# A change to a kernel

A Trainium2 kernel in raw Bass for eight cores. Each change is traced through the code before it is run; then its result is given, and at the end why.

## The inputs

From the reference program:

~~~python
D_MODEL = 1024
BATCH = 8
SEQ = 2048
DEPTH = 4
DEC_BATCH = 128
DEC_SEQ = 4
PAST_LEN = 16384
PAGE_SIZE = 128
N_MIXERS = 2
N_CONV = (DEPTH + 1) // 2
N_POOL = DEPTH // 2
CONV_W = 3
POOL_WINDOWS = (2, 4, 8, 16)
N_POOL_GROUPS = len(POOL_WINDOWS)
POOL_GROUP = D_MODEL // N_POOL_GROUPS
POOL_HIST = max(POOL_WINDOWS) - 1
D_FF = 2816
N_NORMS = 6
EPS = 1e-6
kernel_name = "macaron_conv_pool_hybrid_step"
def setup_inputs(seed: int = 0) -> dict:
    key = jax.random.key(seed)
    ks = jax.random.split(key, 14)
    f32 = jnp.float32
    nrm = lambda k, shape, sc: jax.random.normal(k, shape, f32) * sc
    return {
        "x_prompt": nrm(ks[0], (BATCH, SEQ, D_MODEL), 1.0),
        "x_sample": nrm(ks[1], (DEC_BATCH, DEC_SEQ, D_MODEL), 1.0),
        "state_conv": nrm(ks[2], (N_CONV, DEC_BATCH, CONV_W - 1, D_MODEL), 1.0),
        "state_pool": nrm(ks[3], (N_POOL, DEC_BATCH, POOL_HIST, D_MODEL), 1.0),
        "norm_gains": 1.0 + nrm(ks[4], (DEPTH, N_NORMS, D_MODEL), 0.1),
        "ffn_w_gate": nrm(ks[5], (DEPTH, 2, D_MODEL, D_FF), D_MODEL ** -0.5),
        "ffn_w_up": nrm(ks[6], (DEPTH, 2, D_MODEL, D_FF), D_MODEL ** -0.5),
        "ffn_w_down": nrm(ks[7], (DEPTH, 2, D_FF, D_MODEL), D_FF ** -0.5),
        "conv_w_in": nrm(ks[8], (N_CONV, D_MODEL, 3 * D_MODEL), D_MODEL ** -0.5),
        "conv_kernel": nrm(ks[9], (N_CONV, CONV_W, D_MODEL), CONV_W ** -0.5),
        "conv_w_out": nrm(ks[10], (N_CONV, D_MODEL, D_MODEL), D_MODEL ** -0.5),
        "pool_w_group": nrm(ks[11], (N_POOL, N_POOL_GROUPS, POOL_GROUP, POOL_GROUP), POOL_GROUP ** -0.5),
        "pool_scale": 1.0 + nrm(ks[12], (N_POOL, D_MODEL), 0.1),
    }
~~~

## The kernel

This version passes the check below. Parts that the changes do not touch are left out, as marked.

~~~python
import heapq
import numpy as np
import concourse.bass as bass
import concourse.mybir as mybir
from concourse.bass_utils import run_bass_kernel_spmd
F32 = mybir.dt.float32
BF16 = mybir.dt.bfloat16
AF = mybir.ActivationFunctionType
ALU = mybir.AluOpType
AX = mybir.AxisListType
D = 1024
NCH = 8
NFC = 22
G0 = 16
NPR = 1024
NSS = 8
NTOK = 1056
TS = 352
NTILE = 3
NPASS = 2
PAD = 16
ACW = PAD + TS
EPS = 1e-6
# ... lines 24 to 32 stand in the diff
def c_act(n, sb=False):
    return 0.172 + 0.000833 * n + (0.022 if sb else 0.0)
# ... lines 35 to 41 stand in the diff
class Sched:
    def __init__(self, nc):
        self.nc = nc
        self.ops = []
        self.lastw = {}
        self.readers = {}
        self.sem = {n: nc.alloc_semaphore("s_" + n) for n in ("pe", "act", "dve", "pool")}
# ... lines 49 to 62 left out
    def op(self, eng, fns, cost, reads=(), writes=(), vts=(), prio=0, margin=0.0, dma=None, nbytes=0,
           tbl=None, final=False, wvt=False):
        o = Op()
        o.idx = len(self.ops)
        o.eng = eng
        o.fns = fns if isinstance(fns, list) else [fns]
        o.cost = cost
        o.prio = (prio, o.idx)
        o.margin = margin
        o.tbl = tbl
        o.final = final
        o.dma = (self.dma_sem(dma), nbytes) if dma else None
        deps = {}
        def dep(d, kind):
            if d is not None and d is not o:
                if deps.get(d.idx, "war") == "war":
                    deps[d.idx] = kind
        for r in reads:
            dep(self.lastw.get(r), "raw")
        for w in writes:
            dep(self.lastw.get(w), "waw")
            for q in self.readers.get(w, ()):
                dep(q, "war")
        for r in reads:
            self.readers.setdefault(r, []).append(o)
        for w in writes:
            self.lastw[w] = o
            self.readers[w] = []
        o.valloc = []
        o.vuse = list(vts)
        for v in vts:
            if not self.vt_ops[v]:
# ... lines 95 to 101 stand in the diff
        o.ndep = len(deps)
        for d in deps:
            self.ops[d].succ.append(o)
        o.ready = 0.0
        o.end = None
        o.bank = None
        self.ops.append(o)
# ... lines 109 to 121 left out
    def deadlines(self):
# ... lines 123 to 128 left out
        for o in reversed(self.glob):
            d = due.get(o.idx, t + 50.0)
            end = d + o.cost
            for q in o.succ:
                end = min(end, late[q.idx] - (0.0 if q.eng == o.eng else LAT[o.eng]) - q.margin)
            for i in self.after.get(o.idx, ()):
                end = min(end, late[i] - LAT[o.eng])
# ... lines 136 to 151 left out
    def run(self):
# ... lines 153 to 157 left out
        self.after = {}
# ... lines 159 to 182 left out
        while done < n:
            best = None
            for e in engs:
# ... lines 186 to 191 left out
                while a:
                    pr, i = a[0]
                    o = ops[i]
                    if o.valloc:
# ... lines 196 to 199 left out
                        st = max(free[e], max(banks[b]["t"] for b in bk))
                    else:
                        st = free[e]
# ... lines 203 to 235 left out
            st, e, i, ina = best
# ... lines 237 to 351 left out
    def emit(self, streams, finals):
# ... lines 353 to 355 left out
        class FirstWait:
# ... lines 357 to 359 left out
            def __getattr__(self, name):
# ... lines 361 to 363 left out
                def g(*a, **k):
                    ins = attr(*a, **k)
                    if self._pend is not None and hasattr(ins, "_wait_ge"):
                        s_, v_ = self._pend
                        self._pend = None
                        ins._wait_ge(s_, v_)
# ... lines 370 to 380 left out
        with nc.Block() as block:
# ... lines 382 to 394 left out
            def _(h):
                replay("sp", h)
                for s, v in finals.items():
                    h.wait_ge(sem(s), v)
def build_program():
    nc = bass.Bass("TRN2", target_bir_lowering=False)
    S = Sched(nc)
    TW = NCH * TS
    x_in = nc.dram_tensor("x_in", [NPASS, NTILE, 128, TW], F32, kind="ExternalInput").ap()
    sconv = nc.dram_tensor("sconv", [2, NPASS, 128, NCH * 16], F32, kind="ExternalInput").ap()
    spool = nc.dram_tensor("spool", [2, NPASS, 128, NCH * NSS * 19], F32, kind="ExternalInput").ap()
# ... lines 406 to 410 left out
    params_d = nc.dram_tensor("params", [128, 256], F32, kind="ExternalInput").ap()
    y_o = nc.dram_tensor("y_o", [NPASS, NTILE, 128, TW], F32, kind="ExternalOutput").ap()
    cs_p = nc.dram_tensor("cs_p", [2, 128, NCH * 2], F32, kind="ExternalOutput").ap()
    cs_s = nc.dram_tensor("cs_s", [2, NPASS, 128, NCH * 16], F32, kind="ExternalOutput").ap()
    ps_p = nc.dram_tensor("ps_p", [2, 128, NCH * PAD], F32, kind="ExternalOutput").ap()
    ps_s = nc.dram_tensor("ps_s", [2, NPASS, 128, NCH * NSS * 19], F32, kind="ExternalOutput").ap()
    sb = nc.alloc_sbuf_tensor
    x = [sb(f"x{t}", [128, NCH, TS], F32) for t in range(NTILE)]
    h = [sb(f"h{t}", [128, NCH, TS], BF16) for t in range(NTILE)]
    accb = [sb(f"acc{t}", [128, NCH, ACW], F32) for t in range(NTILE + 1)]
# ... lines 421 to 427 stand in the diff
        return f, w, [("h", t, c) if own else ("sqp", c) for c in range(NCH)]
# ... lines 429 to 435 stand in the diff
    tiny = sb("tiny", [128, 1], F32)
    invc = sb("invc", [128, 4, PAD], F32)
    chist = sb("chist", [128, NCH, 16], F32)
    csamp = sb("csamp", [128, NCH, 16], F32)
    convh = sb("convh", [128, 2, NCH, 2], F32)
    poolh = sb("poolh", [128, 2, NCH, PAD], F32)
    pinit = sb("pinit", [128, 4], F32)
    tmpf = sb("tmpf", [128, 2, PAD], F32)
    wins = sb("wins", [128, 2, 64], F32)
    SCR = 2368
    scr = sb("scr", [128, SCR], F32)
# ... lines 447 to 449 left out
    SPW = NCH * NSS * 19
    winb = [scr[:, SPW + i * 368:SPW + (i + 1) * 368] for i in range(3)]
    CONV_KEYS = [("z", i, k) for i in range(3) for k in ("h", "m", "s", "sh")] + [("tb", i) for i in range(3)]
    POOL_KEYS = ["S0", "S1"] + [("win", i) for i in range(3)]
    banks = [nc.alloc_psum_tensor(f"ps{i}", [128, 512], F32) for i in range(NBANK)]
    def B(v):
        return banks[S.vbank[v]]
# ... lines 457 to 463 stand in the diff
             writes=[("x", 0, c) for c in (2 * i, 2 * i + 1)], dma=f"xs{i}", nbytes=2 * TS * 512, prio=-3)
    S.op("dve", lambda v: v.memset(ones_bf[:], 1.0), 0.2, writes=["ones"])
    S.op("dve", lambda v: v.memset(epst[:], EPS), 0.1, writes=["eps"])
    S.op("dve", lambda v: v.memset(convh[:], 0.0), 0.1, writes=[("convh", 0), ("convh", 1)])
    S.op("dve", lambda v: v.memset(poolh[:], 0.0), 0.3, writes=[("poolh", 0), ("poolh", 1)])
    for g in range(4):
        w = 2 << g
        S.op("pool", lambda v, g=g, w=w: v.memset(invc[:, g, :], 1.0 / w), 0.1, writes=[("invc", g)], prio=-3)
        for i in range(min(w - 1, 15)):
            S.op("pool", lambda v, g=g, i=i: v.memset(invc[:, g, i:i + 1], 1.0 / (i + 1)), 0.1, writes=[("invc", g)], prio=-3)
    gv = params[:, 0:192].rearrange("p (l n c) -> p l n c", l=NLAYER, n=6)
    for n in (1, 5):
# ... lines 476 to 484 stand in the diff
        st["ru"] = (u0 + n) % RG
        k = min(n, RG - u0)
        for i, u, k in ((0, u0, k), (k, 0, n - k)):
            if k:
                S.op("pool", lambda g_, i=i, u=u, k=k: g_.dma_start(out=ring[:, u:u + k, :].rearrange("p a b -> p (a b)"),
                                                                    in_=src[:, i * 256:(i + k) * 256]),
                     0.55, reads=st["behind"], writes=[("ru", u + a) for a in range(k)], dma=f"ring{st['ld'] % 28}", nbytes=k * 65536, prio=-1)
                st["ld"] += 1
# ... lines 493 to 496 left out
    def rk(units, b0, b1):
        return [("ru", u) for u in units[b0 // 2:(b1 + 1) // 2]]
    def role(a, new):
        ks = {"acc": [("acc", a, c) for c in range(NCH)] + [("ah", a)], "g0": [("g0", a, jj) for jj in range(G0)],
              "gc": [("gc", a, u, c) for u in range(2) for c in range(NCH)]}
        S.claim(ks[new], [k for r in ks if r != new for k in ks[r]])
    def piece(n, f, reads, v, vts):
        for b0 in range(0, n, PIECE):
            b1 = min(n, b0 + PIECE)
            def fo(pe, b0=b0, b1=b1):
                for b in range(b0, b1):
                    mm = f(pe, b, b == 0, b == n - 1)
# ... lines 509 to 520 stand in the diff
        def ones_mm(src, lo, hi, first, last, ks):
            def f(pe):
                for c in range(lo, hi):
                    mm = pe.matmul(B(v)[:, 0:TS], lhsT=ones_bf[:], rhs=src[:, c, :], start=(first and c == lo), stop=(last and c == hi - 1))
                return mm
            S.op("pe", f, (hi - lo) * MM, reads=["ones"] + ks, vts=[v], prio=P_STAT, margin=0.6)
        def add(dst, i0, i1, n, reads, writes):
            S.op("dve", lambda v_: v_.tensor_tensor(out=dst, in0=room[:, i0:i0 + n, :], in1=room[:, i1:i1 + n, :], op=ALU.add),
                 c_dve(n * TS), reads=reads, writes=writes, prio=P_CH, margin=0.1)
        if m == 8:
            for c0 in range(0, NCH, step):
                cs = list(range(c0, c0 + step))
# ... lines 533 to 539 stand in the diff
            add(room[:, 0:2, :], 0, 2, 2, fk(0, 4), fk(0, 2))
            srcs(range(4, 6), room[:, 2:4, :], [fk(2, 3), fk(3, 4)])
            add(room[:, 0:2, :], 0, 2, 2, fk(0, 4), fk(0, 2))
            srcs(range(6, 8), room[:, 2:4, :], [fk(2, 3), fk(3, 4)])
            if m == 2:
                add(sqs[q][:], 0, 2, 2, fk(0, 4), qk)
            else:
                add(room[:, 0:2, :], 0, 2, 2, fk(0, 4), fk(0, 2))
                add(sqs[q][:, 0:1, :], 0, 1, 1, fk(0, 2), qk)
            ones_mm(sqs[q], 0, m, True, True, qk)
        stat_finish(t, v)
    def sq_wide(t, src, key, off):
        def s(cs, out, oks):
            c0, n = cs[0], len(cs)
            S.op("act", lambda a: a.activation(out=out[:, 0:n, :], in_=src[:, c0:c0 + n, off:off + TS], func=AF.Square),
                 c_act(n * TS, True), reads=[(key, t, c) for c in cs], writes=sum(oks[0:n], []), prio=P_CH, margin=0.1)
        return s
    def bank_out(t, dc, v, gain, out, oks, sqscale=None, fin=False):
# ... lines 558 to 564 stand in the diff
        S.op("act", lambda a: a.activation(out=accb[a_][:, dc, PAD:ACW], in_=B(v)[:, 0:TS], func=AF.Copy, scale=params[:, gain:gain + 1]),
# ... lines 566 to 584 stand in the diff
        for hf in range(2):
            o = 4 * hf
            ak = [("acc", a_, o + i) for i in range(4)]
            xk = [("x", t, o + i) for i in range(4)]
            S.op("dve", lambda v, o=o: v.tensor_tensor(out=A[:, o:o + 4, PAD:ACW], in0=A[:, o:o + 4, PAD:ACW], in1=r4, op=ALU.mult),
                 c_dve(4 * TS), reads=ak + [("rr", b)], writes=ak, prio=P_CH, margin=0.1)
            S.op("dve", lambda v, o=o: v.tensor_tensor(out=x[t][:, o:o + 4, :], in0=x[t][:, o:o + 4, :],
# ... lines 592 to 598 stand in the diff
        for o, n in ((0, 3), (3, 3), (6, 2)):
            rn = bass.AP(rr[b][:].tensor, rr[b][:].offset, [list(rr[b][:].ap[0]), [0, n], [1, TS]])
            ak = [("acc", a_, o + i) for i in range(n)]
            xk = [("x", t, o + i) for i in range(n)]
            S.op("dve", lambda v, o=o, n=n, rn=rn: v.tensor_tensor(out=A[:, o:o + n, PAD:ACW], in0=A[:, o:o + n, PAD:ACW], in1=rn, op=ALU.mult),
                 c_dve(n * TS), reads=ak + [("rr", b)] + order, writes=ak, prio=P_CH)
            S.op("dve", lambda v, o=o, n=n: v.tensor_tensor(out=x[t][:, o:o + n, :], in0=x[t][:, o:o + n, :], in1=A[:, o:o + n, PAD:ACW], op=ALU.add),
                 c_dve(n * TS), reads=ak + xk, writes=xk, prio=P_CH)
            order = xk
            S.op("sp", lambda e, o=o, n=n: e.dma_start(out=y_o[p, t][:, o * TS:(o + n) * TS],
                                                       in_=x[t][:, o:o + n, :].rearrange("p a b -> p (a b)")), 0.06,
                 reads=xk, dma=f"yl{o}", nbytes=n * TS * 512, final=True)
    later = []
    def gview(t, u, jj):
        a_ = cur[t]
        if jj < G0:
            return accw[a_][:, jj * TS:(jj + 1) * TS], ("g0", a_, jj)
        return gt[u][:, jj - G0, :], ("g", u, jj - G0)
    def ffn_ab(t, u, jj, slot, k1=False):
        q = st["q"] % 3
        st["q"] += 1
        va, vb = S.vt(), S.vt()
        for v, o in ((va, 0), (vb, 8)):
            def fa(pe, v=v, o=o):
                for k in range(NCH):
                    mm = pe.matmul(B(v)[:, 0:TS], lhsT=blk(slot, o + k), rhs=h[t][:, k, :],
                                   start=(k == 0), stop=(k == NCH - 1))
                return mm
            if k1:
# ... lines 628 to 634 stand in the diff
             c_act(TS), writes=[("sa", q)], vts=[va], prio=P_EV, tbl="silu")
        gv_, gk = gview(t, u, jj)
        S.op("dve", lambda v_: v_.tensor_tensor(out=gv_, in0=B(vb)[:, 0:TS], in1=sa[q][:], op=ALU.mult),
             c_dve(TS), reads=[("sa", q)], writes=[gk], vts=[vb], prio=P_EV)
    def ffn_down(t, u, gains, wds, m, fin):
        gs = [gview(t, u, jj) for jj in range(NFC)]
        cur[t], cur[NTILE] = cur[NTILE], cur[t]
        role(cur[t], "acc")
        def half(cs, out, oks):
            for i, dc in enumerate(cs):
                v = S.vt()
                def f1(pe, b, s_, e_, v=v, dc=dc):
                    return pe.matmul(B(v)[:, 0:TS], lhsT=blk(wds[dc], b), rhs=gs[b][0], start=s_, stop=e_)
                piece(NFC, f1, lambda b0, b1, dc=dc: [g[1] for g in gs[b0:b1]] + rk(wds[dc], b0, b1), v, [v])
                bank_out(t, dc, v, gains + dc, out[:, i, :], oks[i], fin=fin)
        norm_stats(t, half, m, step=1 if fin else 4)
# ... lines 651 to 653 left out
    NWARM = 34
    def first_half():
        S.op("act", lambda a: a.activation(out=tiny[:], in_=epst[:], func=AF.Ln), 0.2, reads=["eps"], writes=["tiny"], prio=-3, tbl="lnexp")
        wv = S.vt()
        for i in range(NWARM):
            def wf(pe):
                for _ in range(4):
# ... lines 661 to 671 stand in the diff
                ffn_ab(0, 0, k, slots[k], k == 0)
            if k >= LEAD:
                ffn_ab(1, 0, k - LEAD, slots[k - LEAD], k == LEAD)
        for jj in range(G0):
            ffn_ab(2, 0, jj, slots[jj])
    def ffn(f, finish, m, first=False, extra=None):
        l, n = f // 2, 1 + 4 * (f % 2)
        if first:
            first_half()
            st["ord"] = 1
        else:
            slots = [load_ab(f, jj) for jj in range(G0)]
# ... lines 684 to 690 stand in the diff
        wds = [load_w(wd[f, dc], NFC // 2) for dc in range(NCH)]
        if extra is not None:
            extra()
        for t in range(NTILE):
            u = st["u"] % 2
            st["u"] += 1
            for jj in range(G0, NFC):
                ffn_ab(t, u, jj, slots[jj - G0])
            fin = f == 2 * NLAYER - 1 and m(t) == 8
            if fin:
                S.op("act", lambda a: a.activation(out=tiny[:], in_=epst[:], func=AF.Ln), 0.2, reads=["eps", ("sa", (st["q"] - 1) % 3)],
                     writes=["tiny"], prio=P_EV, tbl="lnexp")
            ffn_down(t, u, gcol(l, n, 0), wds, m(t), fin)
            while later:
                later.pop(0)()
            finish(t)
    def s6(ap):
        return ap.rearrange("p (s k) -> p s k", k=6)
    def s4(ap):
        return ap.rearrange("p (s k) -> p s k", k=4)
    def conv_tile(j, p, t, slots, wos, finish):
        last = p == NPASS - 1
        kcol = lambda k, c: 192 + (j * 3 + k) * 8 + c
        u = st["u"] % 2
        st["u"] += 1
        smp = t == NTILE - 1
        npr = NPR - 2 * TS if smp else TS
        W = npr + (48 if smp else 0)
        sp_ = cur[NTILE]
        def gc(c):
            return accw[sp_][:, (u * NCH + c) * TS:(u * NCH + c + 1) * TS]
        for c in range(NCH):
            iz = st["z"] % 3
            st["z"] += 1
            q = st["q"] % 3
            st["q"] += 1
# ... lines 727 to 744 left out
            if smp:
# ... lines 746 to 748 left out
                S.op("pool", lambda g_, z=z, c=c, npr=npr: g_.tensor_copy(
                    out=s6(z[:, 2 + npr:2 + npr + 48])[:, :, 0:2], in_=chist[:, c, :].rearrange("p (s k) -> p s k", k=2)),
                    0.2, reads=["chist"], writes=[("z", iz, "sh")], prio=P_EV)
                S.op("pool", lambda g_, z=z, c=c, npr=npr: g_.tensor_copy(
                    out=csamp[:, c, :].rearrange("p (s k) -> p s k", k=2), in_=s6(z[:, 2 + npr:2 + npr + 48])[:, :, 4:6]),
                    0.2, reads=zk, writes=[("csamp", c)], prio=P_EV)
            S.op("pool", lambda g_, z=z, c=c, npr=npr: g_.tensor_copy(out=convh[:, j, c, :], in_=z[:, npr:npr + 2]), 0.2,
                 reads=zk, writes=[("convh", j, c)], prio=P_EV)
            k0, k1, k2 = kcol(0, c), kcol(1, c), kcol(2, c)
            S.op("act", lambda a, z=z, t_=t_, W=W, k0=k0: a.activation(out=t_[:, 0:W], in_=z[:, 0:W], func=AF.Copy,
                                                                    scale=params[:, k0:k0 + 1]), c_act(W, True) + 0.09,
                 reads=zk + ["params"], writes=[("tb", iz)], prio=P_EV)
            for kk, off in ((k1, 1), (k2, 2)):
                S.op("dve", lambda v_, z=z, t_=t_, W=W, kk=kk, off=off: v_.scalar_tensor_tensor(
                    out=t_[:, 0:W], in0=z[:, off:off + W], scalar=params[:, kk:kk + 1], in1=t_[:, 0:W],
                    op0=ALU.mult, op1=ALU.add), c_dve(W), reads=zk + [("tb", iz)], writes=[("tb", iz)], prio=P_EV)
            S.op("dve", lambda v_, t_=t_, vb=vb, npr=npr, u=u, c=c: v_.tensor_tensor(
                out=gc(c)[:, 0:npr], in0=B(vb)[:, 0:npr], in1=t_[:, 0:npr], op=ALU.mult), c_dve(npr),
                reads=[("tb", iz)], writes=[("gc", sp_, u, c)], vts=[vb], prio=P_EV)
            if smp:
                S.op("dve", lambda v_, t_=t_, vb=vb, npr=npr, u=u, c=c: v_.tensor_tensor(
                    out=s4(gc(c)[:, npr:TS]), in0=s4(B(vb)[:, npr:TS]), in1=s6(t_[:, npr + 2:npr + 50])[:, :, 0:4], op=ALU.mult),
                    0.2, reads=[("tb", iz)], writes=[("gc", sp_, u, c)], vts=[vb], prio=P_EV)
        if smp:
            S.op("sp", lambda e: e.dma_start(out=cs_s[j, p], in_=csamp[:].rearrange("p a b -> p (a b)")), 0.06,
                 reads=[("csamp", c) for c in range(NCH)], dma="cs_s", nbytes=65536, final=True)
            if last:
                S.op("sp", lambda e: e.dma_start(out=cs_p[j], in_=convh[:, j].rearrange("p a b -> p (a b)")), 0.06,
                     reads=[("convh", j, c) for c in range(NCH)], dma="cs_p", nbytes=8192, final=True)
        def half(cs, out, oks):
            for i, dc in enumerate(cs):
                v = S.vt()
                def fw(pe, v=v, dc=dc):
                    for cc in range(NCH):
                        mm = pe.matmul(B(v)[:, 0:TS], lhsT=blk(wos[dc], cc), rhs=gc(cc),
                                       start=(cc == 0), stop=(cc == NCH - 1))
                    return mm
                gk = [("gc", sp_, u, cc) for cc in range(NCH)]
                S.op("pe", fw, NCH * MM, reads=gk + rk(wos[dc], 0, 8), vts=[v])
                bank_out(t, dc, v, gcol(2 * j, 3, dc), out[:, i, :], oks[i])
        norm_stats(t, half, M1)
        finish(t)
    def conv_mixer(l, p, finish):
# ... lines 792 to 798 stand in the diff
        role(cur[NTILE], "gc")
        for t in range(NTILE):
            conv_tile(j, p, t, slots, wos, finish)
    def pool_prep(l, p):
        j = l // 2
        S.claim(POOL_KEYS, CONV_KEYS)
        S.op("sp", lambda e: e.dma_start(out=scr[:, 0:SPW], in_=spool[j, p]), 0.06,
             writes=["S0", "S1"],
             dma="spool", nbytes=SPW * 512)
    def pool_tile(l, p, t, wpool, finish):
        j = l // 2
        last = p == NPASS - 1
        smp = t == NTILE - 1
        npr = NPR - 2 * TS if smp else TS
        a_ = cur[t]
        A = accb[a_]
        Sv = scr[:, 0:SPW].rearrange("p (a b) -> p a b", b=19)
        S.op("act", lambda a: a.activation(out=A[:, :, 0:PAD], in_=poolh[:, j], func=AF.Copy), 0.35,
             reads=[("poolh", j)], writes=[("ah", a_)], prio=P_CH)
        S.op("act", lambda a: a.activation(out=poolh[:, j], in_=A[:, :, npr:npr + PAD], func=AF.Copy), 0.35,
             reads=[("acc", a_, c) for c in range(NCH)], writes=[("poolh", j)], prio=P_CH)
        if smp:
            S.op("act", lambda a: a.activation(
                out=scr[:, 0:SPW].rearrange("p (c s k) -> p c s k", c=NCH, k=19)[:, :, :, 15:19],
                in_=A[:, :, PAD + npr:ACW].rearrange("p c (s k) -> p c s k", k=4), func=AF.Copy),
                 0.5, reads=[("acc", a_, c) for c in range(NCH)] + ["S0"], writes=["S1"], prio=P_CH)
            S.op("sp", lambda e: e.dma_start(out=ps_s[j, p], in_=scr[:, 0:SPW]), 0.06, reads=["S0", "S1"], dma="ps_s",
                 nbytes=SPW * 512, final=True)
            if last:
                S.op("sp", lambda e: e.dma_start(out=ps_p[j], in_=poolh[:, j].rearrange("p a b -> p (a b)")), 0.06,
                     reads=[("poolh", j)], dma="ps_p", nbytes=65536, final=True)
        for g in range(4):
            w = 2 << g
            if g >= 2:
                S.op("dve", lambda v_, g=g, w=w: v_.tensor_reduce(out=pinit[:, 2 * g - 4:2 * g - 2], in_=A[:, 2 * g:2 * g + 2, PAD - w:PAD],
# ... lines 834 to 847 stand in the diff
                    w2 = winb[k2_]
                    S.op("pool", lambda v_, w2=w2, c=c: v_.tensor_tensor(out=w2[:, 0:npr + 2], in0=A[:, c, PAD - 2:PAD + npr],
                                                                         in1=A[:, c, PAD - 3:PAD - 1 + npr], op=ALU.add),
                         c_pool(npr), reads=uk, writes=[("win", k2_)], prio=P_CH)
                    S.op("pool", lambda v_, w2=w2, win=win: v_.tensor_tensor(out=win[:, 0:npr], in0=w2[:, 2:2 + npr],
                                                                             in1=w2[:, 0:npr], op=ALU.add),
                         c_pool(npr), reads=[("win", k2_)], writes=[("win", k)], prio=P_CH)
                else:
# ... lines 856 to 862 stand in the diff
                    out=h[t][:, c, o0:npr], in0=win[:, o0:npr], scalar=1.0 / w, in1=A[:, c, PAD + o0:PAD + npr],
                    op0=ALU.mult, op1=ALU.subtract), c_dve(npr), reads=uk + [("win", k)], writes=[("h", t, c)],
                    prio=P_CH, margin=0.1)
                if first:
                    S.op("dve", lambda v_, win=win, g=g, c=c: v_.tensor_tensor(out=tmpf[:, c % 2, :], in0=win[:, 0:PAD], in1=invc[:, g, :], op=ALU.mult),
                         0.2, reads=[("win", k), ("invc", g)], writes=[("tmpf", c % 2)], prio=P_CH)
                    S.op("dve", lambda v_, c=c: v_.tensor_tensor(out=h[t][:, c, 0:PAD], in0=tmpf[:, c % 2, :], in1=A[:, c, PAD:2 * PAD], op=ALU.subtract),
                         0.2, reads=[("tmpf", c % 2)] + uk, writes=[("h", t, c)], prio=P_CH)
            if smp:
                a0 = scr[:, g * 2 * NSS * 19:(g + 1) * 2 * NSS * 19]
                S.op("dve", lambda v_, g=g, w=w, a0=a0: v_.tensor_reduce(
                    out=wins[:, g % 2, :].rearrange("p (a b) -> p a b", b=4), in_=win_view(a0, w), axis=AX.X, op=ALU.add),
# ... lines 875 to 880 stand in the diff
                        reads=[("wins", g % 2), "S0", "S1"], writes=[("h", t, c)], prio=P_CH)
        def half(cs, out, oks):
            for i, dc in enumerate(cs):
                v = S.vt()
                g = dc // 2
                def fp(pe, v=v, dc=dc, g=g):
                    for cc in range(2):
                        o_ = (g * 2 + cc) * 2 + dc % 2
                        mm = pe.matmul(B(v)[:, 0:TS], lhsT=blk(wpool, o_), rhs=h[t][:, 2 * g + cc, :], start=(cc == 0), stop=(cc == 1))
# ... lines 890 to 897 stand in the diff
        return bass.AP(base.tensor, base.offset, [list(base.ap[0]), [19, 2 * NSS], [1, 4], [1, w]])
    def load_x(p, t, eng, parts, behind=(), prio=-2):
        n = NCH // parts
        for i in range(parts):
            S.op(eng, lambda e, i=i: e.dma_start(out=x[t][:, n * i:n * i + n, :].rearrange("p a b -> p (a b)"),
                                                 in_=x_in[p, t][:, n * i * TS:(i + 1) * n * TS]), 0.55 if eng == "pool" else 0.06, reads=behind,
                 writes=[("x", t, c) for c in range(n * i, n * i + n)], dma=f"x{eng}{t}{i}", nbytes=n * TS * 512, prio=(prio if behind else -1) if eng == "pool" else 0)
    def store_y(p, t):
        for hf in range(2):
            S.op("sp", lambda e, hf=hf: e.dma_start(out=y_o[p, t][:, hf * 4 * TS:(hf + 1) * 4 * TS],
                                                    in_=x[t][:, 4 * hf:4 * hf + 4, :].rearrange("p a b -> p (a b)")), 0.06,
                 reads=[("x", t, c) for c in range(4 * hf, 4 * hf + 4)], dma=f"y{t}{hf}", nbytes=4 * TS * 512, final=True)
    for p in range(NPASS):
        for l in range(NLAYER):
            conv = l % 2 == 0
            if not conv:
                pool_prep(l, p)
# ... lines 915 to 926 stand in the diff
                    return
                postnorm(t)
                if l + 1 < NLAYER:
                    prenorm(l + 1, 0, t, M1)
                else:
                    store_y(p, t)
# ... lines 933 to 939 stand in the diff
                conv_mixer(l, p, fin2)
            last = p == NPASS - 1 and l == NLAYER - 1
            ffn(2 * l + 1, fin3, lambda t, last=last: 8 if last and t == NTILE - 1 else M1)
    S.plan(PLAN)
    S.finish()
    nc._sched = S
# ... lines 946 to 966 left out
def make_inputs(x_prompt, x_sample, state_conv, state_pool, norm_gains, ffn_w_gate, ffn_w_up, ffn_w_down,
# ... lines 968 to 971 left out
    shared["params"] = build_params(f(norm_gains), f(conv_kernel), f(pool_scale))
    in_maps = []
    for i in range(N_CORES):
        xin = np.empty((NPASS, NTILE, 128, NCH, TS), np.float32)
        sc = np.empty((2, NPASS, 128, NCH, NSS, 2), np.float32)
        sp = np.zeros((2, NPASS, 128, NCH, NSS, 19), np.float32)
        for p in range(NPASS):
            b0 = i * 16 + p * NSS
            tok = np.concatenate([x_prompt[i, p * NPR:(p + 1) * NPR], x_sample[b0:b0 + NSS].reshape(NSS * 4, D)], 0)
# ... lines 981 to 1014 left out
~~~

## The check

Each version is built for the chip and then run in the instruction-level simulator with its race detector on. The run must end, and the outputs must be finite and agree with the reference within bounds. A version can fail by a data race, a semaphore race, a deadlock, NaN or inf, wrong values, a read of memory that it has not written, or a refusal by the build. The simulator fills memory that was never written with NaN and refuses most reads of bytes that still belong to an earlier tile.

## Change 1, to the kernel above

~~~diff
--- before.py
+++ after.py
@@ -24,9 +24,12 @@
 N_CORES = 8
 PLAN = 4
 PIECE = 11
-M1, MP1, MP2, MP3, MP4 = 1, 8, 8, 8, 1
+M1 = 1
+MP = ((1, 8, 1), (1, 8, 1), (1, 8, 8), (1, 1, 8))
+WIDE = ((0, 1, 0), (0, 0, 0))
+COPY = (1, 0, 0)
 NLAYER = 4
-RG = 150
+RG = 149
 NBANK = 8
 LAT = {"pe": 0.22, "act": 0.10, "dve": 0.10, "pool": 0.12, "sp": 0.05}
 MM = 0.1490
@@ -35,7 +38,7 @@
 def c_dve(n):
     return 0.150 + 0.001042 * n
 def c_pool(n):
-    return 0.190 + 0.00217 * n
+    return 0.200 + 0.0023 * n
 class Op:
     __slots__ = ("eng", "fns", "cost", "prio", "deps", "succ", "ndep", "ready", "end", "dma", "valloc",
                  "vuse", "bank", "margin", "tbl", "tok", "final", "idx", "clock", "deps0", "key")
@@ -95,7 +98,8 @@
                 o.valloc.append(v)
             else:
                 for q in self.vt_ops[v]:
-                    dep(q, "raw" if q.eng == "pe" or wvt else "war")
+                    if wvt or q.eng == "pe" or q.eng != eng:
+                        dep(q, "raw" if q.eng == "pe" or wvt else "war")
             self.vt_ops[v].append(o)
         o.deps = deps
         o.succ = []
@@ -421,7 +425,7 @@
     accw = [a[:].rearrange("p a b -> p (a b)").bitcast(BF16) for a in accb]
     cur = list(range(NTILE)) + [NTILE]
     sqp = sb("sqp", [128, 4, TS], F32)
-    sqs = [sb(f"sqs{i}", [128, 2, TS], BF16) for i in range(2)]
+    sqs = [sb(f"sqs{i}", [128, 1, TS], BF16) for i in range(3)]
     def sq_room(t, own):
         f = h[t][:].rearrange("p a b -> p (a b)").bitcast(F32).rearrange("p (a b) -> p a b", b=TS) if own else sqp[:]
         w = h[t][:] if own else sqp[:].rearrange("p a b -> p (a b)").bitcast(BF16).rearrange("p (a b) -> p a b", b=TS)
@@ -429,7 +433,7 @@
     gt = [sb(f"gt{i}", [128, NFC - G0, TS], BF16) for i in range(2)]
     ring = sb("ring", [128, RG, 256], BF16)
     sa = [sb(f"sa{i}", [128, TS], F32) for i in range(3)]
-    rr = [sb(f"rr{i}", [128, TS], F32) for i in range(2)]
+    rr = [sb(f"rr{i}", [128, TS], F32) for i in range(NTILE)]
     params = sb("params_sb", [128, 272], F32)
     ones_bf = sb("ones_bf", [128, 128], BF16)
     epst = sb("epst", [128, 1], F32)
@@ -457,7 +461,7 @@
     def gcol(l, n, c):
         return (l * 6 + n) * 8 + c
     P_STAT, P_EV, P_CH = -2, 0, 1
-    S.op("sp", lambda e: e.dma_start(out=params[:, 0:256], in_=params_d), 0.43, writes=["params0"], dma="params", nbytes=131072)
+    S.op("sp", lambda e: e.dma_start(out=params[:, 0:256], in_=params_d), 0.43, writes=["params0"], dma="params", nbytes=131072, prio=-4)
     for i in range(4):
         S.op("sp", lambda e, i=i: e.dma_start(out=x[0][:, 2 * i:2 * i + 2, :].rearrange("p a b -> p (a b)"),
                                               in_=x_in[0, 0][:, 2 * i * TS:(2 * i + 2) * TS]), 0.43,
@@ -476,9 +480,11 @@
         S.op("dve", lambda v, n=n: v.tensor_scalar(out=gv[:, :, n, :], in0=gv[:, :, n, :], scalar1=0.5, scalar2=None, op0=ALU.mult),
              0.2, reads=["params0"], writes=["params"])
     for j in range(2):
+        S.op("dve", lambda v, j=j: v.tensor_scalar(out=params[:, 240 + j * 8:242 + j * 8], in0=params[:, 240 + j * 8:242 + j * 8], scalar1=0.5,
+                                                   scalar2=None, op0=ALU.mult), 0.1, reads=["params0"], writes=["params"])
         S.op("dve", lambda v, j=j: v.tensor_tensor(out=params[:, 256 + j * 8:264 + j * 8], in0=params[:, 240 + j * 8:248 + j * 8],
-                                                   in1=gv[:, 2 * j + 1, 3, :], op=ALU.mult), 0.2, reads=["params0"], writes=["params"])
-    st = {"ru": 0, "ld": 0, "q": 0, "u": 0, "z": 0, "w": 0, "sqs": 0, "behind": [("x", 0, 2)], "ord": 1}
+                                                   in1=gv[:, 2 * j + 1, 3, :], op=ALU.mult), 0.2, reads=["params", "params0"], writes=["params"])
+    st = {"ru": 0, "ld": 0, "q": 0, "u": 0, "z": 0, "w": 0, "sqs": 0, "behind": [("invc", g) for g in range(4)], "ord": 1}
     def load_w(src, n):
         u0 = st["ru"]
         units = [(u0 + i) % RG for i in range(n)]
@@ -509,12 +515,12 @@
                 return mm
             S.op("pe", fo, (b1 - b0) * MM, reads=reads(b0, b1), vts=[v])
     def stat_finish(t, v):
-        b = t % 2
+        b = t
         S.op("act", [lambda a: a.activation(out=B(v)[:, 0:TS], in_=B(v)[:, 0:TS], func=AF.Ln, scale=1.0 / D, bias=epst[:, 0:1]),
                      lambda a: a.activation(out=rr[b][:], in_=B(v)[:, 0:TS], func=AF.Exp, scale=-0.5)],
              2 * c_act(TS) + 0.15, reads=["eps"], writes=[("rr", b)], vts=[v], prio=P_CH, margin=0.2, tbl="lnexp", wvt=True)
     def norm_stats(t, srcs, m, own=True, step=4):
-        b = t % 2
+        b = t
         v = S.vt(stat=True)
         room, room8, keys = sq_room(t, own)
         fk = lambda lo, hi: keys[2 * lo:2 * hi]
@@ -533,7 +539,7 @@
                 srcs(cs, room8[:, c0:c0 + step, :], [[keys[c]] for c in cs])
                 ones_mm(room8, c0, c0 + step, c0 == 0, c0 + step == NCH, [keys[c] for c in cs])
         else:
-            q = st["sqs"] % 2
+            q = st["sqs"] % 3
             st["sqs"] += 1
             qk = [("sqs", q)]
             srcs(range(4), room, [fk(i, i + 1) for i in range(4)])
@@ -558,7 +564,8 @@
         sc = dict(scale=params[:, sqscale:sqscale + 1]) if sqscale is not None else {}
         a_ = cur[t]
         if fin:
-            S.op("act", lambda a: a.activation(out=out, in_=B(v)[:, 0:TS], func=AF.Square), c_act(TS), writes=oks, vts=[v], prio=P_EV)
+            S.op("act", lambda a: a.activation(out=out, in_=B(v)[:, 0:TS], func=AF.Square, **sc), c_act(TS) + (0.09 if sc else 0.0),
+                 reads=["params"] if sc else [], writes=oks, vts=[v], prio=P_EV)
             S.op("dve", lambda d: d.tensor_scalar(out=accb[a_][:, dc, PAD:ACW], in0=B(v)[:, 0:TS], scalar1=params[:, gain:gain + 1], scalar2=None,
                                                   op0=ALU.mult), c_dve(TS), reads=["params"], writes=[("acc", a_, dc)], vts=[v], prio=P_EV)
             return
@@ -566,19 +573,31 @@
              c_act(TS) + 0.09, reads=["params"], writes=[("acc", a_, dc)], vts=[v], prio=P_EV)
         S.op("act", lambda a: a.activation(out=out, in_=B(v)[:, 0:TS], func=AF.Square, **sc),
              c_act(TS) + (0.09 if sc else 0.0), reads=["params"], writes=oks, vts=[v], prio=P_EV)
-    def prenorm(l, n, t, m, to_u=False, step=4):
-        b = t % 2
+    def prenorm(l, n, t, m, to_u=False, step=4, wide=False):
+        b = t
         norm_stats(t, sq_wide(t, x[t], "x", 0), m, step=step)
         a_ = cur[t]
+        if wide:
+            for c in range(NCH):
+                g = gcol(l, n, c)
+                S.op("act", lambda a, c=c, g=g: a.activation(out=accb[a_][:, c, PAD:ACW], in_=x[t][:, c, :], func=AF.Copy, scale=params[:, g:g + 1]),
+                     c_act(TS, True) + 0.07, reads=["params", ("x", t, c)], writes=[("acc", a_, c)], prio=P_CH, margin=0.1)
+            r4 = bass.AP(rr[b][:].tensor, rr[b][:].offset, [list(rr[b][:].ap[0]), [0, 4], [1, TS]])
+            for o in (0, 4):
+                dst = accb[a_][:, o:o + 4, PAD:ACW] if to_u else h[t][:, o:o + 4, :]
+                S.op("dve", lambda v, o=o, dst=dst: v.tensor_tensor(out=dst, in0=accb[a_][:, o:o + 4, PAD:ACW], in1=r4, op=ALU.mult),
+                     c_dve(4 * TS), reads=[("acc", a_, c) for c in range(o, o + 4)] + [("rr", b)],
+                     writes=[("acc", a_, c) if to_u else ("h", t, c) for c in range(o, o + 4)], prio=P_CH, margin=0.1)
+            return
         for c in range(NCH):
             g = gcol(l, n, c)
             dst = accb[a_][:, c, PAD:ACW] if to_u else h[t][:, c, :]
             S.op("dve", lambda v, c=c, g=g, dst=dst: v.scalar_tensor_tensor(
                 out=dst, in0=x[t][:, c, :], scalar=params[:, g:g + 1], in1=rr[b][:], op0=ALU.mult, op1=ALU.mult),
-                c_dve(TS) + 0.02, reads=[("x", t, c), ("rr", b), "params"], writes=[("acc", a_, c) if to_u else ("h", t, c)],
+                c_dve(TS) + (0.18 if to_u else 0.06), reads=[("x", t, c), ("rr", b), "params"], writes=[("acc", a_, c) if to_u else ("h", t, c)],
                 prio=P_CH, margin=0.1)
     def postnorm(t):
-        b = t % 2
+        b = t
         a_ = cur[t]
         A = accb[a_]
         r4 = bass.AP(rr[b][:].tensor, rr[b][:].offset, [list(rr[b][:].ap[0]), [0, 4], [1, TS]])
@@ -592,7 +611,7 @@
                                                        in1=A[:, o:o + 4, PAD:ACW], op=ALU.add),
                  c_dve(4 * TS), reads=ak + xk, writes=xk, prio=P_CH, margin=0.1)
     def last_out(p, t):
-        b = t % 2
+        b = t
         a_ = cur[t]
         A = accb[a_]
         order = []
@@ -628,7 +647,7 @@
                 for k in range(NCH):
                     S.op("pe", lambda pe, v=v, o=o, k=k: pe.matmul(B(v)[:, 0:TS], lhsT=blk(slot, o + k), rhs=h[t][:, k, :],
                                                                    start=(k == 0), stop=(k == NCH - 1)),
-                         MM, reads=[("h", t, k)] + rk(slot, o + k, o + k + 1), vts=[v])
+                         MM, reads=[("h", t, k)] + rk(slot, o + k, o + k + 1), writes=["main_order"] if st["ord"] else [], vts=[v])
                 continue
             S.op("pe", fa, NCH * MM, reads=[("h", t, k) for k in range(NCH)] + rk(slot, o, o + 8), writes=["main_order"] if st["ord"] else [], vts=[v])
         S.op("act", lambda a: a.activation(out=sa[q][:], in_=B(va)[:, 0:TS], func=AF.Silu),
@@ -661,11 +680,11 @@
                     mm = pe.matmul(B(wv)[:, 0:128], lhsT=ones_bf[:], rhs=ones_bf[:], start=True, stop=True)
                 return mm
             S.op("pe", wf, 0.36, reads=["ones"], vts=[wv], prio=20)
-        load_x(0, 1, "pool", 4, [("x", 0, 2)])
+        load_x(0, 1, "pool", 2, st["behind"])
         slots = [load_w(wab[0, 0][:, 0:1024], 4) + load_w(wab[0, 0][:, 1024:2048], 4)] + [load_ab(0, jj) for jj in range(1, G0)]
-        load_x(0, 2, "pool", 2, [("x", 0, 2)], -1)
+        load_x(0, 2, "pool", 2, st["behind"], -1)
         prenorm(0, 0, 0, 8, step=2)
-        prenorm(0, 0, 1, 8, step=2)
+        prenorm(0, 0, 1, 8, step=4)
         prenorm(0, 0, 2, M1)
         for k in range(G0 + LEAD):
             if k < G0:
@@ -684,7 +703,7 @@
             for t in range(NTILE):
                 role(cur[t], "g0")
                 for jj in range(G0):
-                    ffn_ab(t, 0, jj, slots[jj])
+                    ffn_ab(t, 0, jj, slots[jj], jj == 0 and f % 2 == 1)
                 while later:
                     later.pop(0)()
         slots = [load_ab(f, jj) for jj in range(G0, NFC)]
@@ -792,7 +811,7 @@
         j = l // 2
         last = p == NPASS - 1
         S.claim(CONV_KEYS, POOL_KEYS)
-        S.op("sp", lambda e: e.dma_start(out=chist[:].rearrange("p a b -> p (a b)"), in_=sconv[j, p]), 0.06,
+        S.op("sp", lambda e: e.dma_start(out=chist[:].rearrange("p a b -> p (a b)"), in_=sconv[j, p]), 0.06, reads=[("x", 1, 7)] if p == j == 0 else [],
              writes=["chist"], dma="chist", nbytes=65536)
         slots = [load_w(wci[j, c], 12) for c in range(NCH)]
         wos = [load_w(wco[j, dc], 4) for dc in range(NCH)]
@@ -834,14 +853,20 @@
                                                                  axis=AX.X, op=ALU.add), 0.2,
                      reads=[("ah", a_)], writes=[("pinit", g)], prio=P_CH)
             for c in (2 * g, 2 * g + 1):
-                k = st["w"] % 3
-                st["w"] += 1
-                win = winb[k]
+                if g:
+                    k = st["w"] % 3
+                    st["w"] += 1
+                    win = winb[k]
                 uk = [("acc", a_, c), ("ah", a_)]
                 if g == 0:
-                    S.op("pool", lambda v_, win=win, c=c: v_.tensor_tensor(out=win[:, 0:npr], in0=A[:, c, PAD:PAD + npr],
-                                                                           in1=A[:, c, PAD - 1:PAD - 1 + npr], op=ALU.add),
-                         c_pool(npr), reads=uk, writes=[("win", k)], prio=P_CH)
+                    S.op("pool", lambda v_, c=c: v_.tensor_tensor(out=h[t][:, c, 0:npr], in0=A[:, c, PAD - 1:PAD - 1 + npr],
+                                                                  in1=A[:, c, PAD:PAD + npr], op=ALU.subtract),
+                         c_pool(npr), reads=uk, writes=[("h", t, c)], prio=P_CH)
+                    if p == 0 and t == 0:
+                        S.op("pool", lambda v_, c=c: v_.tensor_tensor(out=h[t][:, c, 0:1], in0=A[:, c, PAD:PAD + 1],
+                                                                      in1=A[:, c, PAD:PAD + 1], op=ALU.subtract),
+                             0.2, reads=uk, writes=[("h", t, c)], prio=P_CH)
+                    continue
                 elif g == 1:
                     k2_ = st["w"] % 3
                     st["w"] += 1
@@ -856,7 +881,7 @@
                     S.op("dve", lambda v_, win=win, c=c, w=w: v_.tensor_tensor_scan(
                         out=win[:, 0:npr], data0=A[:, c, PAD:PAD + npr], data1=A[:, c, PAD - w:PAD - w + npr],
                         initial=pinit[:, c - 4:c - 3], op0=ALU.add, op1=ALU.subtract),
-                        0.15 + 0.0021 * npr, reads=uk + [("pinit", g)], writes=[("win", k)], prio=P_CH)
+                        0.15 + 0.0024 * npr, reads=uk + [("pinit", g)], writes=[("win", k)], prio=P_CH)
                 first = p == 0 and t == 0
                 o0 = PAD if first else 0
                 S.op("dve", lambda v_, win=win, c=c, w=w, o0=o0: v_.scalar_tensor_tensor(
@@ -875,6 +900,12 @@
                     0.15 + 0.00105 * 64 * w, reads=["S0", "S1"], writes=[("wins", g % 2)], prio=P_CH)
                 for cc in range(2):
                     c = 2 * g + cc
+                    if g == 0:
+                        S.op("dve", lambda v_, w=w, c=c, cc=cc: v_.scalar_tensor_tensor(
+                            out=s4(h[t][:, c, npr:TS]), in0=Sv[:, c * NSS:(c + 1) * NSS, 15:19], scalar=-2.0,
+                            in1=s4(wins[:, 0, cc * 32:cc * 32 + 32]), op0=ALU.mult, op1=ALU.add), 0.2,
+                            reads=[("wins", 0), "S0", "S1"], writes=[("h", t, c)], prio=P_CH)
+                        continue
                     S.op("dve", lambda v_, g=g, w=w, c=c, cc=cc: v_.scalar_tensor_tensor(
                         out=s4(h[t][:, c, npr:TS]), in0=s4(wins[:, g % 2, cc * 32:cc * 32 + 32]), scalar=1.0 / w,
                         in1=Sv[:, c * NSS:(c + 1) * NSS, 15:19], op0=ALU.mult, op1=ALU.subtract), 0.2,
@@ -890,8 +921,8 @@
                     return mm
                 hk = [("h", t, 2 * g), ("h", t, 2 * g + 1)]
                 S.op("pe", fp, 2 * MM, reads=hk + rk(wpool, g * 4, g * 4 + 4), writes=["pool_order"], vts=[v], prio=P_STAT, margin=0.6)
-                bank_out(t, dc, v, 256 + j * 8 + dc, out[:, i, :], oks[i], 240 + j * 8 + dc)
-        norm_stats(t, half, MP3, own=False)
+                bank_out(t, dc, v, 256 + j * 8 + dc, out[:, i, :], oks[i], 240 + j * 8 + dc, fin=COPY[t])
+        norm_stats(t, half, MP[2][t], own=False)
         finish(t)
     def win_view(a0, w):
         base = a0[:, 15 - w + 1:15 - w + 2]
@@ -915,12 +946,12 @@
             wpool = []
             def fin1(t, l=l, p=p, conv=conv, wpool=wpool):
                 postnorm(t)
-                prenorm(l, 2, t, M1 if conv else MP2, to_u=not conv)
+                prenorm(l, 2, t, M1 if conv else MP[1][t], to_u=not conv, wide=not conv and WIDE[0][t])
                 if not conv:
                     pool_tile(l, p, t, wpool, fin2)
             def fin2(t, l=l, conv=conv):
                 postnorm(t)
-                prenorm(l, 4, t, M1 if conv else MP4)
+                prenorm(l, 4, t, M1 if conv else MP[3][t], wide=not conv and WIDE[1][t])
             def fin3(t, l=l, p=p):
                 if p == NPASS - 1 and l == NLAYER - 1 and t == NTILE - 1:
                     last_out(p, t)
@@ -933,7 +964,7 @@
                     if p + 1 < NPASS:
                         load_x(p + 1, t, "sp", 2)
                         later.append(lambda t=t: prenorm(0, 0, t, M1))
-            ffn(2 * l, fin1, lambda t, conv=conv: M1 if conv else MP1, p == 0 and l == 0,
+            ffn(2 * l, fin1, lambda t, conv=conv: M1 if conv else MP[0][t], p == 0 and l == 0,
                 None if conv else lambda l=l, wpool=wpool: wpool.extend(load_w(wpl[l // 2], 8)))
             st["behind"] = []
             if conv:
~~~

### Trace

1. Hunks in order.
- Constants: MP, WIDE and COPY tables replace MP1..MP4; RG goes 150 to 149.
- `c_pool` cost.
- `op`: a dependency between two same-engine, non-PE users of one PSUM value is dropped unless `wvt`.
- `sqs` becomes 3 x [128,1,TS]; `rr` becomes 3 buffers.
- `params` load priority.
- Columns 240..241 and 248..249 of `params` are halved; `behind` becomes the invc keys.
- `b = t` in five places; `sqs` index `% 3`.
- `bank_out` with `fin` takes sqscale; `prenorm` gains `wide`.
- k1 matmuls write `main_order`; first-half loads use two parts; k1 applies for odd f.
- chist load reads ("x",1,7).
- Pool group 0 is rewritten on GpSimd; its sample form is new; pool stats use MP[2][t] and COPY[t].

2. Space, since the ring shrank by one unit. Bytes per partition: x 33792, h 16896, acc 47104, sqp 5632, sqs 2112, gt 8448, ring 76288, sa 4224, rr 4224, params 1088, ones 256, epst and tiny 8, invc 256, chist 512, csamp 512, convh 128, poolh 1024, pinit 16, tmpf 128, wins 512, scr 9472. The sum is 212632. The Trainium skill's SBUF page gives about 208 KiB usable on trn2, which is about 212,800. That leaves about 200 bytes; rounding epst, tiny and pinit up to 32 bytes costs 72. The net change is +1408 - 704 - 512 = +192. Lines 447 to 449 are left out, but as printed it fits, and with RG 150 it would not.

3. Does a ring of 149 still hold everything loaded before it is read? The first part of an ffn takes 16*8 = 128 units. The second takes 6*8 = 48, plus 8*11 = 88, plus 8 for `wpool`, so 144. Conv takes 8*12 + 8*4 = 128. The maximum, 144, is below 149, so no unit is rewritten ahead of its traced readers. Wrap: u0 = 144, n = 8 gives k = 5 units at 144..148 and 3 units at 0..2, from the two-part loop.

4. Dropped dependency. `if wvt or q.eng == "pe" or q.eng != eng` skips only ACT after ACT or DVE after DVE. In `bank_out` the ACT Copy and ACT Square only read B(v), so either order gives the same values. With `fin`, the DVE read follows the ACT Square because the engines differ, so the two do not collide on the bank. `stat_finish` writes PSUM and has wvt=True. The two DVE reads of vb in the conv sample tile are reads only. Could the bank be released after the textually last user, now perhaps issued first? Release is in left-out lines; the printed lines show each op listing its value in `vuse` and `vt_ops` holding all users. This remains an open risk.

5. `sqs` with one row. The m == 2 branch would write two rows, but M1 = 1 and MP holds only 1 and 8. With m = 1 the write is `sqs[q][:, 0:1, :]` and `ones_mm(sqs[q], 0, 1, ...)` reads c = 0. Shapes agree.

6. `rr`: stat_finish writes rr[t] under ("rr", t). prenorm, postnorm and last_out all read rr[t] under that key. t is at most 2 and there are three buffers. No old `t % 2` remains in the printed readers.

7. Params. For j = 0, DVE halves 240:242 and writes "params"; the product for 256:264 now reads "params", so it has a raw edge to the halving. For j = 1 the columns are 248:250 and 264:272. kcol ends at 192 + 47 = 239, so conv taps are untouched. Gain n = 3 is not among the halved (1, 5). The last writer of "params" is the j = 1 product, and waw edges chain the earlier ones.

8. Does the halving match group 0? With w = 2 the old value is (a[-1]+a[0])/2 - a[0] = (a[-1]-a[0])/2. The new value is `A[PAD-1...] - A[PAD...]`, twice that. Group 0 feeds dc = 0 and 1 through g = dc // 2, whose scales are columns 240 + 8j + dc, exactly the halved two. Gain 256 + 8j + dc and the square's sqscale both carry the 0.5, so the norm sees the old values.

9. Edges of the window. At p = 0, t = 0, token 0 has count 1, so mean minus x is 0; the extra op writes A - A = 0 into h[...,0:1]. It follows the wide write by waw on ("h", t, c), both on GpSimd. At other tiles PAD-1 holds the previous tail through poolh, and `uk` includes ("ah", a_). For the sample tile npr = 320: GpSimd writes 0:320 and DVE writes 320:352 as s4, 8x4. It is wins - 2*last = a[-1]+a[0]-2a[0], again doubled. in0 is [128,8,4], in1 is 32 elements as 8x4, and slot `wins[:, 0]` is g % 2 for g = 0.

10. Legality and names. The GpSimd operands are all SBUF, fp32 in and bf16 out, with no PSUM. For g = 0 `win` and `k` are unset, but `continue` comes before `first` and the lambdas using them; the sample block uses neither. In g = 1, k and k2_ are consecutive mod 3, so distinct.

11. `wide` at t = 1, layers 1 and 3, to_u. ACT writes acc = x * gain with reads ("x",1,c). Its war edge to postnorm's read of acc comes from the acc keys. Two DVE ops then multiply four chunks in place by r4, a zero-step broadcast already used in postnorm, after ("rr",1). In and out are identical patterns, so there is no shifted overlap. pool_tile reads the same acc keys afterwards. The result is x*gain*r as before.

12. Pool stats with m = 1 and own=False at t = 0. room is sqp [128,4,TS] fp32, keys ("sqp",0..7), and fk(i,i+1) gives two keys per fp32 row. Chunks 0-3 fill rows 0..3, the add folds 2:4 into 0:2, chunks 4,5 then 6,7 refill 2:4, and each add's reads cover fk(0,4). All eight squares reach the sum. COPY[0] = 1 picks ACT Square with scale and DVE tensor_scalar, reading "params".

13. Ordering additions. `main_order` on k1 matmuls adds edges from lower to higher trace index, so no cycle arises. A k1 group's matmuls keep start at k = 0 and stop at k = 7 in its own bank; others interleave in other banks without touching its bits. The chist DMA reads ("x",1,7), whose last writer is fin1's postnorm add, already traced. fin2's later write to that x waits for chist, again forwards. `behind` names invc keys written by earlier GpSimd memsets; load_x with 2 parts writes all eight x keys, and sq_wide reads those.

14. Weighing. Arithmetic, keys, ring capacity and space close on printed lines. The riskiest new access is the GpSimd write of h[t][:, c, 0:npr] beside DVE's npr:TS, closed by `writes=[("h", t, c)]` on both. The residue is bank release after unordered ACT readers, and about 130 bytes of slack. The forecast is a pass.

Verdict before the run: it passes the check (chance of passing: 88 in 100).

### Result

The version passed the check. It also gave the right result on a Trainium2 chip.

## Why change 1 passed

A near version failed with a data race:

~~~text
PsumBankConflict: PSUM bank conflict (core 0): Activation READ(ps3) and the earlier DVE READ(ps3) both use PSUM bank 3, partitions 0-31, and nothing orders them: the earlier instruction is DVE instruction #569 and engine Activation is only synchronized with DVE instructions through #555.
[cut]
~~~

From that version to this one:

~~~diff
--- before.py
+++ after.py
@@ -99,6 +99,6 @@
             else:
                 for q in self.vt_ops[v]:
-                    if wvt or q.eng == "pe":
-                        dep(q, "raw")
+                    if wvt or q.eng == "pe" or q.eng != eng:
+                        dep(q, "raw" if q.eng == "pe" or wvt else "war")
             self.vt_ops[v].append(o)
         o.deps = deps
~~~

The easiest break is the relaxed PSUM dependency in `op`. This change makes `bank_out` take its `fin` path for pool tile 0 (`fin=COPY[t]`). There ACT `Square` and DVE `tensor_scalar` both read `B(v)` in one bank. Both are reads, so no key in `reads` or `writes` orders them. Only `if wvt or q.eng == "pe" or q.eng != eng:` does, since the engines differ.

The near version tests `if wvt or q.eng == "pe":` and so drops every ACT-to-DVE edge on a shared PSUM value. Its run reports Activation and DVE both reading ps3, partitions 0-31, with DVE #569 unordered, as ACT is synchronized only through #555. The message does not name the ops; the `fin` pair of `bank_out` is likely. The added clause restores the cross-engine edge and drops only same-engine ones, where one queue serves both reads.

The rule that two engines may not touch one bank and quadrant together, reads included, comes from the message and from the Trainium skill's PSUM page. The other large risk, the doubled group 0 window, is cancelled by halving columns 240:242 and 248:250 before the product into 256 + 8j reads "params".

The trace in hindsight. The forecast was right. Step 4 decided it: it found that differing engines keep their edge, so the `fin` pair does not share the bank at once.

Step 12 is false in "each add's reads cover fk(0, 4)": the last add, into `sqs[q][:, 0:1, :]`, reads `fk(0, 2)`, the two rows it uses, so the conclusion stands.

The space sum in step 2 recounts to 212632, with about 200 bytes left before rounding, but rests on lines 447 to 449 being small; the successful build settles the fit. Step 4's doubt on bank release rests on left-out lines; the simulator pass raised no conflict, and the chip run gave the right result, though neither proves every timing.

To carry over. When a change thins dependencies between users of one PSUM bank, check each pair on different engines, two readers included. Same-engine read pairs can lose their edge, while an ACT and DVE pair in one bank and quadrant needs an order.
